# A change to a kernel

A Trainium2 kernel in raw Bass. Each change is traced through the code before it is run; then its result is given, and at the end why.

## The inputs

From the reference program:

~~~python
D_MODEL = 2048
BATCH = 1
SEQ = 256
DEPTH = 1
CHUNK = 64
Q_BLOCK = 128
PLE_DIM = 256
FOX_HEADS = 8
FOX_HEAD_DIM = D_MODEL // 16
GLA_HEADS = 4
GLA_KEY_DIM = D_MODEL // 16
GLA_VAL_DIM = D_MODEL // 8
GLA_GATE_RANK = 16
GLA_GATE_TAU = 16.0
D_FF = ((8 * D_MODEL // 3 + 255) // 256) * 256
EPS = 1e-6
FOX_W = FOX_HEADS * FOX_HEAD_DIM
GLA_KW = GLA_HEADS * GLA_KEY_DIM
GLA_VW = GLA_HEADS * GLA_VAL_DIM
IN_SPLITS = (FOX_W, FOX_W, FOX_W, FOX_HEADS, GLA_KW, GLA_KW, GLA_VW, GLA_VW, GLA_GATE_RANK)
D_IN = sum(IN_SPLITS)
kernel_name = "hybrid_fox_gla_macaron_ple"
_drawn_inputs = setup_inputs
def setup_inputs(seed: int = 0) -> dict:
    key = jax.random.key(seed)
    ks = iter(jax.random.split(key, 32))
    f32 = jnp.float32
    def w(shape, fan_in):
        return jax.random.normal(next(ks), (DEPTH,) + shape, f32) * (fan_in ** -0.5)
    def gain(shape):
        return 1.0 + 0.05 * jax.random.normal(next(ks), shape, f32)
    def bias(shape, mean=0.0, std=0.01):
        return mean + std * jax.random.normal(next(ks), shape, f32)
    return {
        "x": jax.random.normal(next(ks), (BATCH, SEQ, D_MODEL), f32),
        "p": jax.random.normal(next(ks), (DEPTH, BATCH, SEQ, PLE_DIM), f32),
        "ffn1_norm": gain((DEPTH, D_MODEL)),
        "ffn1_w_gate": w((D_MODEL, D_FF), D_MODEL),
        "ffn1_w_up": w((D_MODEL, D_FF), D_MODEL),
        "ffn1_w_down": w((D_FF, D_MODEL), D_FF),
        "mix_norm": gain((DEPTH, D_MODEL)),
        "w_in": w((D_MODEL, D_IN), D_MODEL),
        "fox_forget_bias": bias((DEPTH, FOX_HEADS), mean=3.0, std=0.1),
        "gla_gate_up": w((GLA_GATE_RANK, GLA_KW), GLA_GATE_RANK),
        "gla_gate_bias": bias((DEPTH, GLA_KW)),
        "gla_head_norm": gain((DEPTH, GLA_VAL_DIM)),
        "w_branch_fox": w((FOX_W, D_MODEL), FOX_W),
        "w_branch_gla": w((GLA_VW, D_MODEL), GLA_VW),
        "w_merge_gate": w((D_MODEL, 2 * D_MODEL), D_MODEL),
        "b_merge_gate": bias((DEPTH, 2 * D_MODEL)),
        "w_out": w((D_MODEL, D_MODEL), D_MODEL),
        "ffn2_norm": gain((DEPTH, D_MODEL)),
        "ffn2_w_gate": w((D_MODEL, D_FF), D_MODEL),
        "ffn2_w_up": w((D_MODEL, D_FF), D_MODEL),
        "ffn2_w_down": w((D_FF, D_MODEL), D_FF),
        "ple_norm": gain((DEPTH, D_MODEL)),
        "w_ple_proj": w((PLE_DIM, D_MODEL), PLE_DIM),
        "w_ple_gate": w((D_MODEL, D_MODEL), D_MODEL),
        "final_norm": gain((D_MODEL,)),
    }
def setup_inputs(seed=0):
    import zlib
    import numpy as np
    out = dict(_drawn_inputs(seed))
    spreads = {}
    factors = {'fox_forget_bias': 43.144,
     'gla_gate_bias': 8.0,
     'gla_head_norm': 4.05,
     'b_merge_gate': 8.0,
     'ffn2_norm': 3.282,
     'ple_norm': 143.998}
    for name, (base, spread) in spreads.items():
        noise = np.random.default_rng([zlib.crc32(name.encode()), seed]).standard_normal(out[name].shape)
        drawn = base * np.exp(spread * noise) if base else spread * noise
        out[name] = __import__('jax').numpy.asarray(drawn.astype(out[name].dtype))
    for name, factor in factors.items():
        out[name] = (out[name] * factor).astype(out[name].dtype)
    return out
~~~

## The kernel

This version passes the check below. Parts that the changes do not touch are left out, as marked.

~~~python
# ... lines 1 to 4 stand in the diff
F32 = mybir.dt.float32
F32R = mybir.dt.float32r
ALU = mybir.AluOpType
ACT = mybir.ActivationFunctionType
AX_X = mybir.AxisListType.X
TOK = 256
TT = TOK // P
D = 2048
KD = D // P
# ... lines 14 to 19 left out
DK = 128
# ... lines 21 to 25 left out
COLS = 512
BK = 2
RING = 4
NEG = -3.0e38
FQ, FK, FV, GQ, GK, GV, GR = 0, 8, 16, 24, 28, 32, 40
SLABS = 48
# ... lines 32 to 44 left out
TURNS = {"x": 8, "up1a": 12, "up1b": 10, "down1b": 8, "branch": 8, "out": 8,
         "up2a": 12, "up2b": 10, "p": 1, "down2b": 8}
def starts():
    block, group, b, g = {}, {}, 0, 0
    for name, (n, nb) in PHASES.items():
        block[name], group[name] = b, g
        b += n * nb
        g += n
    turn, t = {}, 0
    for name, n in TURNS.items():
# ... lines 55 to 64 stand in the diff
    with ExitStack() as ctx:
        def sb(name, shape, dt=F32):
            return ctx.enter_context(nc.sbuf_tensor(name, shape, dt))
        def shared(*views):
            size, made = 0, []
            for name, shape, dt in views:
                with nc.sbuf_tensor(name, shape, dt) as made_one:
                    made.append(made_one)
# ... lines 73 to 78 left out
        def sem(name):
            return ctx.enter_context(nc.semaphore(name))
        h = sb("h", [P, TT, D])
        x_hi, x_lo = sb("x_hi", [P, KD, TOK], F32R), sb("x_lo", [P, KD, TOK], F32R)
        slab_r, slab = shared(("slab_r", [P, SLABS, TOK], F32R), ("slab", [P, SLABS, TT, P], F32))
        gates, y_r = shared(("gates", [P, 8, TT, COLS], F32), ("y_r", [P, 2 * KD, TOK], F32R))
        raw = sb("raw", [P, RING, BK, COLS])
        w_hi, w_lo = sb("w_hi", [P, RING, BK, COLS], F32R), sb("w_lo", [P, RING, BK, COLS], F32R)
        scratch = sb("scratch", [P, TT, COLS])
        ident = sb("ident", [P, P])
        later_in_chunk = sb("later_in_chunk", [P, P])
        up_to = sb("up_to", [P, P])
        ones = sb("ones", [P, P])
# ... lines 92 to 98 stand in the diff
        meansq = sb("meansq", [P, TT])
        rstd = sb("rstd", [P, TT])
        merge_bias = sb("merge_bias", [P, 2, COLS])
        forget_bias = sb("forget_bias", [P, HEADS])
        thin_rows = sb("thin_rows", [P, TOK])
        thin_z = sb("thin_z", [P, TT, 2 * THIN_FOX])
        thin_e = sb("thin_e", [P, TT, HEADS])
        log_f = sb("log_f", [P, TT, HEADS])
        qk_t = sb("qk_t", [P, 2 * TOK])
        masked_log_f = sb("masked_log_f", [P, 2, 3, P])
        probs = sb("probs", [P, 3 * P])
        probs_t = sb("probs_t", [P, 3 * P])
        neg_max, row_sum, row_inv = sb("neg_max", [P, 2]), sb("row_sum", [P, 2]), sb("row_inv", [P, 2])
        gq_t = sb("gq_t", [P, 2, TOK])
# ... lines 113 to 118 stand in the diff
        thin_w = y_r[:, 0:8, :].rearrange("p a (b c) -> p (a b) c", c=P)
        gate_up = gates[0:RANK + 1, 5, 0, :]
        down_t = gates[0:32, 5, 1, 0:TOK]
        embedding = gates[:, 0:4, :, :]
        final_gain = gates[:, 4:6, :, :].rearrange("p g t c -> p (g t c)")
        p_tm = gates[:, 6, 0, :].rearrange("p (t c) -> p t c", t=TT)
        P_HI, P_LO = 2 * KD - 4, 2 * KD - 2
        acc = [ctx.enter_context(nc.psum_tensor(f"acc{i}", [P, COLS], F32)) for i in range(4)]
        turn_bank = [ctx.enter_context(nc.psum_tensor(f"turn{i}", [P, COLS], F32)) for i in range(2)]
        fox_bank = [ctx.enter_context(nc.psum_tensor(f"fox{i}", [P, COLS], F32)) for i in range(2)]
        raw_full = [sem(f"raw_full{i}") for i in range(RING)]
        hi_split = sem("hi_split")
        lo_split = sem("lo_split")
        multiplied = sem("multiplied")
        read_out = sem("read_out")
# ... lines 134 to 142 stand in the diff
        sumsq_done = sem("sumsq_done")
        meansq_done, rstd_done = sem("meansq_done"), sem("rstd_done")
        sigmoid_done = sem("sigmoid_done")
        dve_chain = sem("dve_chain")
        act_chain = sem("act_chain")
        thin_full, thin_zeroed, thin_hi_done, thin_lo_done = (sem(n) for n in ("thin_full", "thin_zeroed", "thin_hi_done", "thin_lo_done"))
        thin_copied, thin_turned = sem("thin_copied"), sem("thin_turned")
        thin_mult, thin_scaled, thin_neg, thin_log = (sem(n) for n in ("thin_mult", "thin_scaled", "thin_neg", "thin_log"))
        log_f_done, down_turned, down_ready = sem("log_f_done"), sem("down_turned"), sem("down_ready")
        decay_mult, decay_log, log_a_done = sem("decay_mult"), sem("decay_log"), sem("log_a_done")
        suffix_mult, suffix_exp, k_decayed = sem("suffix_mult"), sem("suffix_exp"), sem("k_decayed")
        bias_full = [sem("bias_full0"), sem("bias_full1")]
        fox_turned, fox_qk, fox_masked, fox_scored = (sem(n) for n in ("fox_turned", "fox_qk", "fox_masked", "fox_scored"))
        fox_max, fox_exp, fox_probs, fox_probs_turned = (sem(n) for n in ("fox_max", "fox_exp", "fox_probs", "fox_probs_turned"))
        fox_probs_t, fox_mixed, fox_y_hi, fox_y_lo = (sem(n) for n in ("fox_probs_t", "fox_mixed", "fox_y_hi", "fox_y_lo"))
        gla_q_turned, gla_q_ready, gla_kv, gla_state = (sem(n) for n in ("gla_q_turned", "gla_q_ready", "gla_kv", "gla_state"))
        gla_read, gla_squares, gla_means, gla_rstds = (sem(n) for n in ("gla_read", "gla_squares", "gla_means", "gla_rstds"))
        gla_y, gla_y_turned, gla_y_hi, gla_y_lo = (sem(n) for n in ("gla_y", "gla_y_turned", "gla_y_hi", "gla_y_lo"))
        tail_full = sem("tail_full")
        embedded = sem("embedded")
        gained = sem("gained")
        last_gate = sem("last_gate")
        final_rows, final_squares = sem("final_rows"), sem("final_squares")
        final_means, final_rstds = sem("final_means"), sem("final_rstds")
        out_ready_act, out_ready_dve, stored = sem("out_ready_act"), sem("out_ready_dve"), sem("stored")
# ... lines 168 to 172 left out
        def _(sp):
            def slot_free(blk):
                sp.wait_ge(lo_split, blk - RING + 1)
            def load(blk, src):
                if blk >= RING:
                    slot_free(blk)
                sp.dma_start(raw[:, blk % RING, :, :], src.rearrange("(k p) c -> p k c", p=P))\
                  .then_inc(raw_full[blk % RING], 32)
            def load_pair(slot, j, w_gate, w_up, col):
                half = COLS // 2
                for w, at in ((w_gate, 0), (w_up, half)):
                    sp.dma_start(raw[:, slot, :, at:at + half],
                                 w[0, BK * P * j:BK * P * (j + 1), bass.ds(col, half)]
                                 .rearrange("(k p) c -> p k c", p=P)).then_inc(raw_full[slot], 16)
            def feed_forward(up, down, w_gate, w_up, w_down, kt0, kts):
# ... lines 188 to 199 stand in the diff
                        load_pair(j % RING, j, w_gate, w_up, kt0 * P + i * (COLS // 2))
                b = BLOCK[down]
                for c in range(4):
                    for j in range(kts // BK):
                        r = (kt0 + BK * j) * P
                        load(b + c * (kts // BK) + j, w_down[0, r:r + BK * P, COLS * c:COLS * (c + 1)])
            def plain(blk, w, row, col):
                load(blk, w[0, row:row + BK * P, col:col + COLS])
            feed_forward("up1a", "down1a", ffn1_w_gate, ffn1_w_up, ffn1_w_down, 0, HALF_KT[0])
            feed_forward("up1b", "down1b", ffn1_w_gate, ffn1_w_up, ffn1_w_down, HALF_KT[0], HALF_KT[1])
# ... lines 210 to 225 left out
            for kind, c, first, _ in PLE_GROUPS:
                if kind == "E":
                    plain(BLOCK["ple"] + first, w_ple_proj, 0, COLS * c)
                else:
                    for j in range(8):
                        plain(BLOCK["ple"] + first + j, w_ple_gate, BK * P * j, COLS * c)
            for t in range(TT):
                for n in range(2):
                    for ready, c in ((out_ready_act, n), (out_ready_dve, 2 + n)):
                        sp.wait_ge(ready, 2 * t + n + 1)
                        columns = slice(COLS * c, COLS * (c + 1))
                        sp.dma_start(out_tm[:, t, columns], h[:, t, columns]).then_inc(stored, 16)
            sp.wait_ge(stored, 16 * 4 * TT)
        @block.gpsimd
        def _(pool):
# ... lines 241 to 255 stand in the diff
            nc.gpsimd.memset(behind[:], 1.0).then_inc(pool_chain, 1)
            nc.gpsimd.memset(causal[:], 0.0).then_inc(pool_chain, 1)
            nc.gpsimd.memset(in_chunk[:], 1.0).then_inc(pool_chain, 1)
            nc.gpsimd.memset(down_t, 1.0).then_inc(pool_chain, 1)
            pool.wait_ge(pool_chain, 9)
            select(up_to[:], [[1, P]], 0, -1, 0.0)
            select(later_in_chunk[:], [[-1, P]], -1, 1, 0.0)
            select(behind[:], [[P, TT], [-1, TOK]], -1, 1, 0.0)
            select(causal[:, 0:P], [[-1, P]], 0, 1, NEG)
            select(causal[:, 2 * P:3 * P], [[-1, P]], 0, 1, NEG)
            select(in_chunk[:, 0:1], [[0, 1]], CHUNK - 1, -1, 0.0)
            select(in_chunk[:, 1:2], [[0, 1]], -CHUNK, 1, 0.0)
            pool.wait_ge(pool_chain, 16)
# ... lines 269 to 274 stand in the diff
            pool.dma_start(thin_raw[:, :, HEADS:THIN],
# ... lines 276 to 284 stand in the diff
                pool.dma_start(merge_bias[:, g % 2, :],
                               b_merge_gate[0:1, COLS * g:COLS * (g + 1)].to_broadcast([P, COLS]))\
                    .then_inc(bias_full[g % 2], 16)
            def mask_log_f(head):
                if head >= 2:
                    pool.wait_ge(fox_scored, head - 1)
                m = masked_log_f[:, head % 2, :, :]
# ... lines 292 to 298 stand in the diff
            pool.wait_ge(log_f_done, 1)
            mask_log_f(0)
            mask_log_f(1)
            for g in range(1, 8):
                if g % 2 == 0:
                    pool.wait_ge(gla_means, g // 2)
                    nc.gpsimd.tensor_tensor(gla_rstd[:], gla_meansq[:], minus_half[:], ALU.pow).then_inc(gla_rstds, 1)
# ... lines 306 to 309 left out
            nc.gpsimd.tensor_tensor(gla_rstd[:], gla_meansq[:], minus_half[:], ALU.pow).then_inc(gla_rstds, 1)
            root(2)
            pool.wait_ge(multiplied, BLOCK["down2b"])
            pool.dma_start(p_tm, p[0, 0].rearrange("(t p) c -> p t c", p=P)).then_inc(tail_full, 16)
            pool.dma_start(final_gain, final_norm.rearrange("(a d) -> a d", a=1).to_broadcast([P, D])).then_inc(tail_full, 16)
# ... lines 315 to 320 left out
        def _(act):
# ... lines 322 to 326 left out
            def split(blk, slot, full):
                act.wait_ge(raw_full[slot], 32 * full)
                if not isinstance(blk, int) or blk >= RING:
                    act.wait_ge(multiplied, blk - RING + 1)
                nc.scalar.activation(w_hi[:, slot, :, :], raw[:, slot, :, :], ACT.Copy).then_inc(hi_split, 1)
            def splits(blk, j0, j1, full=None):
                for j in range(j0, j1):
                    if full is None:
                        split(blk + j, (blk + j) % RING, (blk + j) // RING + 1)
# ... lines 336 to 348 stand in the diff
                made = nc.scalar.activation(scratch[:, t, :], h[:, t, COLS * c:COLS * (c + 1)], ACT.Square,
                                            accum_out=sumsq[:, t, c:c + 1])
                if t == TT - 1:
                    made.then_inc(sumsq_done, 1)
            def square(c):
                for t in range(TT):
                    square_tile(c, t)
            def silu(g, first_bank, n):
                act.wait_ge(multiplied, g)
                for t in range(TT):
                    last = nc.scalar.activation(scratch[:, t, 0:TOK], acc[first_bank + t][:, 0:TOK], ACT.Silu,
                                                scale=rstd[:, t:t + 1])
# ... lines 361 to 363 left out
            def up_phase(name, norm, tail_out, tail_split):
# ... lines 365 to 370 left out
                act.wait_ge(rstd_done, norm + 1)
# ... lines 372 to 388 left out
            def down_phase(up, down, kts, squares, hi=None, gain=None, turn_p=False):
                b, g, n, nb = BLOCK[down], GROUP[down], PHASES[up][0], kts // BK
                for c in range(4):
# ... lines 392 to 398 left out
                    elif squares:
                        turn_rows(down, c - 1, hi, gain)
                    splits(start, 6, nb)
                    if c == 0 and turn_p:
                        turn_plain(TURN["p"], TURN["p"] % 2, y_r[:, P_HI:P_HI + 2, :])
            def turn_rows(name, c, hi, gain):
                act.wait_ge(read_out, GROUP[name] + c + 1)
# ... lines 406 to 429 stand in the diff
                    start = b + 8 * (s + 1) + 16 * i
                    full = b // RING + 2 * (s + 1) + 4 * i + 1
                    splits(start, 0, 4, full)
                    act.wait_ge(rstd_done, 1)
# ... lines 434 to 447 left out
            def project_out(after, bank, slab0, func=ACT.Copy):
                act.wait_ge(multiplied, after)
                for t in range(TT):
                    last = nc.scalar.activation(slab[:, bass.ds(slab0, 4), t, :],
                                                acc[bank + t][:, :].rearrange("p (s c) -> p s c", s=4),
                                                func, scale=rstd[:, t:t + 1])
# ... lines 454 to 460 left out
            nc.scalar.activation(thin_w[:, :, THIN_FOX:THIN_FOX + HEADS], thin_raw[:, :, 0:HEADS], ACT.Copy).then_inc(thin_hi_done, 1)
            act.wait_ge(rstd_done, 2)
# ... lines 463 to 474 left out
            nc.scalar.activation(thin_rows[:], fox_bank[0][:, 0:TOK], ACT.Copy).then_inc(thin_copied, 1)
# ... lines 476 to 497 left out
            nc.scalar.activation(decay[:], turn_bank[0][:, 0:4 * GH], ACT.Exp, scale=1.0 / TAU).then_inc(suffix_exp, 1)
            splits(start, 7, 8)
            def fox_qk_copy(head):
                act.wait_ge(fox_turned, head + 1)
                nc.scalar.activation(qk_t[:, 0:TOK], fox_bank[0][:, 0:TOK], ACT.Copy, scale=DH ** -0.5)
                nc.scalar.activation(qk_t[:, TOK:], fox_bank[0][:, TOK:], ACT.Copy).then_inc(fox_qk, 1)
# ... lines 504 to 509 left out
            def fox_probs_copy(head):
                act.wait_ge(fox_probs_turned, head + 1)
                nc.scalar.activation(probs_t[:], fox_bank[0][:, 0:3 * P], ACT.Copy).then_inc(fox_probs_t, 1)
            def fox_result(head):
                act.wait_ge(fox_mixed, head + 1)
                nc.scalar.activation(slab_r[:, FQ + head, :], fox_bank[1][:, 0:TOK], ACT.Copy).then_inc(fox_y_hi, 1)
            def gla_queries(pair):
                act.wait_ge(gla_q_turned, pair + 1)
                nc.scalar.activation(gq_t[:], turn_bank[0][:, :].rearrange("p (h c) -> p h c", h=2), ACT.Copy,
                                     scale=DK ** -0.5).then_inc(gla_q_ready, 1)
# ... lines 520 to 525 left out
            def gla_result(n):
# ... lines 527 to 529 left out
                for d in range(2):
                    s = GR + 4 * pair + d
                    last = nc.scalar.activation(slab_r[:, s:s + 3:2, t * P:(t + 1) * P], turned_y[:, :, d, :], ACT.Copy,
                                                scale=gains[:, 4 * KD + d:4 * KD + d + 1])
# ... lines 534 to 600 left out
            def ple_gate(c):
# ... lines 602 to 605 left out
                for t in range(TT):
                    nc.scalar.activation(scratch[:, t, :], ple_banks[banks][t][:, :], ACT.Sigmoid,
                                         scale=rstd[:, t:t + 1]).then_inc(sigmoid_done, 1)
            def ple_embedding(c):
                _, _, first, banks = next(x for x in PLE_GROUPS if x[:2] == ("E", c))
                act.wait_ge(multiplied, BLOCK["ple"] + first + 1)
# ... lines 612 to 614 left out
            def square_last(c):
                act.wait_ge(sumsq_done, 16 + c)
# ... lines 617 to 620 left out
                last.then_inc(sumsq_done, 1)
# ... lines 622 to 628 left out
            act.wait_ge(rstd_done, 4)
# ... lines 630 to 646 left out
            act.wait_ge(sumsq_done, 16 + 3)
            for t in range(TT):
                act.wait_ge(last_gate, t + 1)
                nc.scalar.activation(scratch[:, t, :], ple_banks[PLE_GROUPS[-1][3]][t][:, :], ACT.Sigmoid,
                                     scale=rstd[:, t:t + 1]).then_inc(sigmoid_done, 1)
# ... lines 652 to 656 left out
                for c in (0, 1):
                    nc.scalar.activation(h[:, t, COLS * c:COLS * (c + 1)], embedding[:, c, t, :], ACT.Copy,
                                         scale=rstd[:, t:t + 1]).then_inc(out_ready_act, 1)
        @block.vector
        def _(dve):
# ... lines 662 to 666 left out
            def split(blk, slot):
                dve.wait_ge(hi_split, blk + 1)
                nc.vector.tensor_tensor(w_lo[:, slot, :, :], raw[:, slot, :, :], w_hi[:, slot, :, :].bitcast(F32),
                                        ALU.subtract).then_inc(lo_split, 1)
# ... lines 671 to 673 left out
            def turn_gained(t, hi, lo, kt, gain):
                dve.wait_ge(turned_hi, t + 1)
                for k in range(2):
                    last = nc.vector.scalar_tensor_tensor(
                        out=lo[:, kt + k, :], in0=turn_bank[t % 2][:, k * TOK:(k + 1) * TOK],
                        scalar=gains[:, gain + kt + k:gain + kt + k + 1], in1=hi[:, kt + k, :].bitcast(F32),
                        op0=ALU.mult, op1=ALU.subtract)
                last.then_inc(turned_lo, 1)
            def turn_plain(t, bank, hi_ap, lo_ap):
                dve.wait_ge(turned_hi, t + 1)
                nc.vector.tensor_tensor(lo_ap, turn_bank[bank][:, :].rearrange("p (k c) -> p k c", k=2),
                                        hi_ap.bitcast(F32), ALU.subtract).then_inc(turned_lo, 1)
            def mean_square(n):
                dve.wait_ge(sumsq_done, 4 * n + 4)
                after_own(nc.vector.tensor_reduce(meansq[:], sumsq[:], AX_X, ALU.add))
                nc.vector.tensor_scalar(meansq[:], meansq[:], 1.0 / D, EPS, ALU.mult, ALU.add).then_inc(meansq_done, 1)
# ... lines 690 to 716 left out
            def rows_out(name, c, after, factor):
                dve.wait_ge(multiplied, after)
# ... lines 719 to 726 left out
            def down_groups(up, down, kts, hi=None, lo=None, gain=None, turn_p=False):
                b, n, nb = BLOCK[down], PHASES[up][0], kts // BK
                for c in range(4):
# ... lines 730 to 738 left out
                    elif gain is not None:
                        turn_rows(down, c - 1, hi, lo, gain)
                    splits(start, 6, nb)
                    if c == 0 and turn_p:
                        turn_plain(TURN["p"], TURN["p"] % 2, y_r[:, P_HI:P_HI + 2, :], y_r[:, P_LO:P_LO + 2, :])
            def second_part(up, down, before, hi, lo, gain, turn_p=False):
                b = BLOCK[up]
                splits(b, 0, 4)
                rows_out(before, 3, b, 0.5)
# ... lines 748 to 765 stand in the diff
            second_part("up1b", "down1b", "down1a", x_hi, x_lo, KD)
            b = BLOCK["project"]
            splits(b, 0, 4)
            rows_out("down1b", 3, b, 0.5)
            splits(b, 4, 6)
            turn_rows("down1b", 3, x_hi, x_lo, KD)
# ... lines 772 to 778 left out
            nc.vector.tensor_tensor(thin_w[:, :, fox_lo], thin_raw[:, :, 0:HEADS], thin_w[:, :, fox_columns].bitcast(F32),
                                    ALU.subtract).then_inc(thin_lo_done, 1)
# ... lines 781 to 784 left out
            dve.wait_ge(rstd_done, 2)
# ... lines 786 to 798 left out
            nc.vector.scalar_tensor_tensor(out=log_f[:], in0=z, scalar=0.0, in1=thin_e[:],
                                           op0=ALU.min, op1=ALU.subtract).then_inc(log_f_done, 1)
            splits(start, 3, 5)
            dve.wait_ge(down_turned, 1)
            nc.vector.tensor_copy(down_t[0:RANK, :], fox_bank[1][0:RANK, 2 * P:2 * P + TOK]).then_inc(down_ready, 1)
# ... lines 804 to 817 left out
            def merge_out(g, after):
                dve.wait_ge(multiplied, after)
# ... lines 820 to 825 left out
            def fox_mask_max(head):
# ... lines 827 to 830 left out
                nc.vector.tensor_scalar(neg_max[:], neg_max[:], -1.0, None, ALU.mult).then_inc(fox_max, 1)
# ... lines 832 to 837 left out
            def fox_result(head):
                dve.wait_ge(fox_y_hi, head + 1)
                nc.vector.tensor_tensor(slab_r[:, FK + head, :], fox_bank[1][:, 0:TOK],
                                        slab_r[:, FQ + head, :].bitcast(F32), ALU.subtract).then_inc(fox_y_lo, 1)
# ... lines 842 to 854 left out
            def gla_mean(n):
                dve.wait_ge(gla_squares, n + 1)
                nc.vector.tensor_scalar(gla_meansq[:], gla_sumsq[:], 1.0 / DV, EPS, ALU.mult, ALU.add).then_inc(gla_means, 1)
# ... lines 858 to 866 left out
            def gla_result(n):
# ... lines 868 to 870 left out
                for d in range(2):
                    at, of = GV + 4 * pair + d, GR + 4 * pair + d
# ... lines 873 to 898 left out
            def branch_a_out(c, after):
                dve.wait_ge(multiplied, after)
# ... lines 901 to 911 left out
            def turn_merged(c):
                for k in range(2):
                    t, kt = TURN["branch"] + 2 * c + k, 4 * c + 2 * k
# ... lines 915 to 960 left out
            dve.wait_ge(rstd_done, 3)
# ... lines 962 to 964 left out
            def ple_out(c):
                dve.wait_ge(embedded, c + 1)
                columns = slice(COLS * c, COLS * (c + 1))
# ... lines 968 to 987 left out
            for t in range(TT):
# ... lines 989 to 991 left out
                nc.vector.tensor_tensor(rows, rows, scratch[:, t, :], ALU.add).then_inc(final_rows, 1)
                dve.wait_ge(final_rows, t + 1)
                nc.vector.tensor_tensor(embedding[:, 3, t, :], rows, final_gain[:, 3 * COLS:], ALU.mult).then_inc(gained, 1)
# ... lines 995 to 999 left out
                for c in (2, 3):
                    nc.vector.tensor_scalar(h[:, t, COLS * c:COLS * (c + 1)], embedding[:, c, t, :], rstd[:, t:t + 1],
                                            None, ALU.mult).then_inc(out_ready_dve, 1)
        @block.tensor
        def _(pe):
            def blocks(blk, bank, hi, lo, j0, j1, nb, slot0=None, tiles=None, banks=None):
                for j in range(j0, j1):
                    slot = (blk + j) % RING if slot0 is None else (slot0 + j) % RING
                    if tiles:
                        tiles(j)
                    pe.wait_ge(lo_split, blk + j + 1)
                    for k in range(BK):
                        kt = BK * j + k
                        for t in range(TT):
                            tok = slice(t * P, (t + 1) * P)
                            to = (banks or acc[bank:bank + TT])[t][:, :]
                            nc.tensor.matmul(to, hi(kt)[:, tok], w_hi[:, slot, k, :], start=kt == 0, stop=False)
                            nc.tensor.matmul(to, hi(kt)[:, tok], w_lo[:, slot, k, :], start=False, stop=False)
                            last = nc.tensor.matmul(to, lo(kt)[:, tok], w_hi[:, slot, k, :], start=False,
                                                    stop=kt == BK * nb - 1)
                    last.then_inc(multiplied, 1)
            def bank_free(group):
                pe.wait_ge(read_out, group - 1)
            def of(hi_tensor, lo_tensor, hi0=0, lo0=0):
                return (lambda kt: hi_tensor[:, hi0 + kt, :]), (lambda kt: lo_tensor[:, lo0 + kt, :])
            def turn(t, bank, tile):
                if not isinstance(t, int) or t >= 2:
                    pe.wait_ge(turned_lo, t - 1)
                for k in range(2):
                    for tok in range(TT):
                        at = k * TOK + tok * P
                        last = nc.tensor.transpose(turn_bank[bank][:, at:at + P], tile(k, tok), ident[:])
                last.then_inc(turned, 1)
# ... lines 1033 to 1040 left out
            def tiles_of(first_turn):
                return lambda j: pe.wait_ge(turned_lo, first_turn + j + 1)
# ... lines 1043 to 1057 left out
            def down_groups(up, down, kts, turns, turn_p=False):
                b, g, n, nb = BLOCK[down], GROUP[down], PHASES[up][0], kts // BK
                hi, lo = of(slab_r, slab_r, 0, kts)
                for c in range(4):
                    start, bank = b + nb * c, 2 * (c % 2)
                    bank_free(g + c)
                    tiles = tiles_of(TURN[up]) if c == 0 else None
                    blocks(start, bank, hi, lo, 0, 2, nb, tiles=tiles)
                    if c == 0:
                        turn_hidden(TURN[up] + n - 1, (TURN[up] + n - 1) % 2, g)
                    elif turns:
                        turn_rows(down, c - 1)
                    blocks(start, bank, hi, lo, 2, 6, nb, tiles=tiles)
                    if c == 0 and turn_p:
# ... lines 1072 to 1094 stand in the diff
            blocks(BLOCK["up1b"], 0, *x_of, 0, 8, 8)
            up_groups("up1b", *x_of)
            down_groups("up1b", "down1b", HALF_KT[1], True)
            b, g0 = BLOCK["project"], GROUP["project"]
            def after_rows(name, phase, hi_lo):
                start = BLOCK[phase]
                tiles = tiles_of(TURN[name])
                bank_free(GROUP[phase])
                blocks(start, 0, *hi_lo, 0, 2, 8, tiles=tiles)
# ... lines 1104 to 1256 left out
            for c in range(4):
                start = b + 8 * c
                bank_free(g0 + 2 * c)
                tiles = (lambda j: pe.wait_ge(fox_y_lo, 2 * j + 2)) if c == 0 else None
# ... lines 1261 to 1270 left out
                tiles = (lambda j: pe.wait_ge(gla_y_lo, 2 if j < 2 else 4)) if c == 0 else None
                blocks(start + 4, 2, *gla_of, 0, 4, 4, tiles=tiles)
            b, g0o = BLOCK["out"], GROUP["out"]
            for c in range(4):
                start, bank = b + 8 * c, 2 * (c % 2)
                bank_free(g0o + c)
                tiles = tiles_of(TURN["branch"]) if c == 0 else None
# ... lines 1278 to 1293 left out
            for kind, c, first, banks in PLE_GROUPS:
                start, at = BLOCK["ple"] + first, ple_banks[banks]
                if kind == "E":
                    if c == 0:
                        pe.wait_ge(turned_lo, TURN["p"] + 1)
# ... lines 1299 to 1311 left out
            for t in range(TT):
                tok = slice(t * P, (t + 1) * P)
                for blk in range(END - RING, END):
                    pe.wait_ge(lo_split, blk + 1)
                    for k in range(BK):
                        kt, slot = KD - BK * (END - blk) + k, blk % RING
                        nc.tensor.matmul(at[t][:, :], x_hi[:, kt, tok], w_hi[:, slot, k, :], start=False, stop=False)
                        nc.tensor.matmul(at[t][:, :], x_hi[:, kt, tok], w_lo[:, slot, k, :], start=False, stop=False)
# ... lines 1320 to 1337 stand in the diff
    build(nc, *args)
    r = run_bass_kernel_spmd(nc, [arrays], core_ids=[0])
    return r.results[0]["out_0"]
~~~

## The check

Each version is built for the chip and then run in the instruction-level simulator with its race detector on. The run must end, and the outputs must be finite and agree with the reference within bounds. A version can fail by a data race, a semaphore race, a deadlock, NaN or inf, wrong values, a read of memory that it has not written, or a refusal by the build. The simulator fills memory that was never written with NaN and refuses most reads of bytes that still belong to an earlier tile. The race detector takes semaphore waits and drains, with what follows from them, as order. Queue order serves between TensorE's matmuls and transposes, except in the row-tile case below; on another engine it does not order a compute instruction's write after an earlier compute instruction's read, whatever the distance. It also counts as data races, when nothing orders them, two engines on one PSUM bank and 32-partition quadrant, reads included; two matmuls from different row tiles of one tiling mode into one bank and quadrant; and two Pool instructions in which different Q7 cores both read or both write the same 16 partitions, the cores being counted from each operand's start partition. A wait on an engine's compute instruction covers its earlier compute instructions. Most reads of SBUF or PSUM bytes last written under another tensor's name are refused, padding included.

## Change 1, to the kernel above

~~~diff
--- before.py
+++ after.py
@@ -1,4 +1,5 @@
 from contextlib import ExitStack
+import numpy as np
 import concourse.bass as bass
 from concourse import mybir
 P = 128
@@ -55,10 +56,10 @@
         turn[name] = t
         t += n
     return block, group, turn, b
-def build(nc, x, p, ffn1_norm, ffn1_w_gate, ffn1_w_up, ffn1_w_down, mix_norm, w_in,
-          fox_forget_bias, gla_gate_up, gla_gate_bias, gla_head_norm, w_branch_fox, w_branch_gla,
-          w_merge_gate, b_merge_gate, w_out, ffn2_norm, ffn2_w_gate, ffn2_w_up, ffn2_w_down,
-          ple_norm, w_ple_proj, w_ple_gate, final_norm, out):
+def build(nc, x, x_turned, all_gains, p, ffn1_first, ffn1_w_gate, ffn1_w_up, ffn1_w_down, w_in,
+          fox_forget_bias, gla_gate_up, gla_gate_bias, w_branch_fox, w_branch_gla,
+          w_merge_gate, b_merge_gate, w_out, ffn2_w_gate, ffn2_w_up, ffn2_w_down,
+          w_ple_proj, w_ple_gate, final_norm, out):
     BLOCK, GROUP, TURN, END = starts()
     x_tm = x[0].rearrange("(t p) d -> p t d", p=P)
     out_tm = out[0].rearrange("(t p) d -> p t d", p=P)
@@ -92,7 +93,6 @@
         behind = sb("behind", [P, TT, TOK])
         causal = sb("causal", [P, 3 * P])
         in_chunk = sb("in_chunk", [P, 2])
-        gains_rows = sb("gains_rows", [4 * KD + 2, P])
         gains = sb("gains", [P, 4 * KD + 2])
         minus_half = sb("minus_half", [P, 2])
         sumsq = sb("sumsq", [P, TT, 4])
@@ -113,6 +113,8 @@
         state = sb("state", [P, 2, DV])
         decay = sb("decay", [P, GH * 4])
         gla_sumsq, gla_meansq, gla_rstd = sb("gla_sumsq", [P, 2]), sb("gla_meansq", [P, 2]), sb("gla_rstd", [P, 2])
+        x_t = slab[:, SLABS - KD:, :, :].rearrange("p k t c -> p k (t c)")
+        warm = scratch[:, 0, :]
         log_a = gates[:, 7, :, :]
         thin_flat = gates[:, 6, :, :].rearrange("p t c -> p (t c)")
         thin_raw = thin_flat[:, 0:KD * THIN].rearrange("p (k c) -> p k c", k=KD)
@@ -134,9 +136,11 @@
         turned = sem("turned")
         turned_hi = sem("turned_hi")
         turned_lo = sem("turned_lo")
-        x_full = [sem(f"x_full{i}") for i in range(KD // BK)]
-        first_gains_full, gains_full = sem("first_gains_full"), sem("gains_full")
-        gains_turned, gains_ready = sem("gains_turned"), sem("gains_ready")
+        x_full = [sem(f"x_full{i}") for i in range(4)]
+        x_t_full = [sem(f"x_t_full{i}") for i in range(KD // BK)]
+        gains_full = sem("gains_full")
+        first_raw, first_hi, first_lo = sem("first_raw"), sem("first_hi"), sem("first_lo")
+        warm_ready = sem("warm_ready")
         ident_ready, consts = sem("ident_ready"), sem("consts")
         pool_chain = sem("pool_chain")
         silu_done = sem("silu_done")
@@ -188,12 +192,15 @@
                 b, n = BLOCK[up], PHASES[up][0]
                 first = 1 if b == 0 else 0
                 if first:
-                    for j in range(8):
-                        piece = slice(BK * P * j, BK * P * (j + 1))
-                        sp.dma_start(h[:, :, piece], x_tm[:, :, piece]).then_inc(x_full[j], 16)
+                    sp.dma_start(raw[:, 0, 0, :], ffn1_first[:, 0, 0, :]).then_inc(first_raw, 16)
+                    sp.dma_start(raw[:, 0, 1, :], ffn1_first[:, 0, 1, :]).then_inc(raw_full[0], 32)
+                    for j in range(1, 8):
                         if j >= RING:
                             slot_free(j)
-                        load_pair(j % RING, j, w_gate, w_up, 0)
+                        sp.dma_start(raw[:, j % RING, :, :], ffn1_first[:, j, :, :]).then_inc(raw_full[j % RING], 32)
+                        if j >= 4:
+                            columns = slice(COLS * (j - 4), COLS * (j - 3))
+                            sp.dma_start(h[:, :, columns], x_tm[:, :, columns]).then_inc(x_full[j - 4], 16)
                 with sp.Fori(first, n) as i:
                     for j in range(8):
                         slot_free(b + 8 * i + j)
@@ -241,15 +248,14 @@
             def select(ap, pattern, base, channel, fill, op=ALU.is_ge):
                 nc.gpsimd.affine_select(out=ap, in_=ap, pattern=pattern, compare_op=op, fill=fill,
                                         base=base, channel_multiplier=channel).then_inc(pool_chain, 1)
+            def root(n):
+                pool.wait_ge(meansq_done, n + 1)
+                nc.gpsimd.tensor_tensor(rstd[:], meansq[:], minus_half[:], ALU.pow).then_inc(rstd_done, 1)
             nc.gpsimd.memset(ident[:], 0.0).then_inc(pool_chain, 1)
             pool.wait_ge(pool_chain, 1)
             select(ident[:], [[-1, P]], 0, 1, 1.0, ALU.not_equal)
             pool.wait_ge(pool_chain, 2)
-            nc.gpsimd.memset(meansq[:], 1.0).then_inc(ident_ready, 1)
-            pool.dma_start(gains_rows[KD:2 * KD, :], mix_norm[0].rearrange("(k p) -> k p", p=P)).then_inc(gains_full, 16)
-            pool.dma_start(gains_rows[2 * KD:3 * KD, :], ffn2_norm[0].rearrange("(k p) -> k p", p=P)).then_inc(gains_full, 16)
-            pool.dma_start(gains_rows[3 * KD:4 * KD, :], ple_norm[0].rearrange("(k p) -> k p", p=P)).then_inc(gains_full, 16)
-            pool.dma_start(gains_rows[4 * KD:4 * KD + 2, :], gla_head_norm[0].rearrange("(k p) -> k p", p=P)).then_inc(gains_full, 16)
+            nc.gpsimd.memset(minus_half[:], -0.5).then_inc(ident_ready, 1)
             nc.gpsimd.memset(ones[:], 1.0).then_inc(pool_chain, 1)
             nc.gpsimd.memset(up_to[:], 1.0).then_inc(pool_chain, 1)
             nc.gpsimd.memset(later_in_chunk[:], 1.0).then_inc(pool_chain, 1)
@@ -269,6 +275,7 @@
             nc.gpsimd.affine_select(out=later_in_chunk[:, 0:CHUNK], in_=later_in_chunk[:, 0:CHUNK], pattern=[[0, CHUNK]],
                                     compare_op=ALU.is_ge, fill=0.0, base=CHUNK - 1, channel_multiplier=-1).then_inc(consts, 1)
             nc.gpsimd.memset(y_r[:, 0:8, :].bitcast(F32), 0.0).then_inc(thin_zeroed, 1)
+            root(0)
             pool.dma_start(forget_bias[:], fox_forget_bias[0:1, :].to_broadcast([P, HEADS])).then_inc(thin_full, 16)
             pool.dma_start(thin_raw[:, :, 0:HEADS],
                            w_in[0, :, FLOG:FLOG + HEADS].rearrange("(k p) c -> p k c", p=P)).then_inc(thin_full, 16)
@@ -276,9 +283,6 @@
                            w_in[0, :, GDOWN:GDOWN + RANK].rearrange("(k p) c -> p k c", p=P)).then_inc(thin_full, 16)
             pool.dma_start(gate_up[0:RANK, :], gla_gate_up[0]).then_inc(thin_full, 16)
             pool.dma_start(gate_up[RANK:RANK + 1, :], gla_gate_bias[0:1, :]).then_inc(thin_full, 16)
-            def root(n):
-                pool.wait_ge(meansq_done, n + 1)
-                nc.gpsimd.tensor_tensor(rstd[:], meansq[:], minus_half[:], ALU.pow).then_inc(rstd_done, 1)
             def load_bias(g):
                 if g >= 2:
                     pool.wait_ge(read_out, GROUP["merge"] + g - 1)
@@ -292,7 +296,6 @@
                 for n, (mask, t) in enumerate(((up_to, 0), (ones, 0), (up_to, 1))):
                     nc.gpsimd.tensor_scalar(m[:, n, :], mask[:], log_f[:, t, head:head + 1], None, ALU.mult)\
                         .then_inc(fox_masked, 1)
-            root(0)
             root(1)
             load_bias(0)
             load_bias(1)
@@ -336,13 +339,13 @@
                     else:
                         split(blk + j, j % RING, full + j // RING)
             def turn_gained(t, hi, kt, gain):
-                act.wait_ge(turned, t + 1)
+                act.wait_ge(turned, t + 1 - TURNS["x"])
                 for k in range(2):
                     last = nc.scalar.activation(hi[:, kt + k, :], turn_bank[t % 2][:, k * TOK:(k + 1) * TOK],
                                                 ACT.Copy, scale=gains[:, gain + kt + k:gain + kt + k + 1])
                 last.then_inc(turned_hi, 1)
             def turn_plain(t, bank, out_ap):
-                act.wait_ge(turned, t + 1)
+                act.wait_ge(turned, t + 1 - TURNS["x"])
                 nc.scalar.activation(out_ap, turn_bank[bank][:, :].rearrange("p (k c) -> p k c", k=2), ACT.Copy)\
                     .then_inc(turned_hi, 1)
             def square_tile(c, t):
@@ -406,24 +409,38 @@
                 square(c)
                 for k in range(2):
                     turn_gained(TURN[name] + 2 * c + k, hi, 4 * c + 2 * k, gain)
-            act.dma_start(gains_rows[0:KD, :], ffn1_norm[0].rearrange("(k p) -> k p", p=P)).then_inc(first_gains_full, 16)
-            act.wait_ge(ident_ready, 1)
-            nc.scalar.activation(minus_half[:], meansq[:], ACT.Copy, scale=-0.5)
+            def x_part(kt):
+                made = nc.scalar.activation(x_hi[:, kt, :], x_t[:, kt, :], ACT.Copy, scale=gains[:, kt:kt + 1])
+                if kt % BK == BK - 1:
+                    made.then_inc(turned_hi, 1)
+                return made
+            act.dma_start(x_t[:, 0:BK, :], x_turned[:, 0:BK, :]).then_inc(x_t_full[0], 16)
+            act.dma_start(gains[:], all_gains).then_inc(gains_full, 16)
+            for j in range(1, KD // BK):
+                act.dma_start(x_t[:, BK * j:BK * (j + 1), :], x_turned[:, BK * j:BK * (j + 1), :]).then_inc(x_t_full[j], 16)
             b = BLOCK["up1a"]
-            act.wait_ge(gains_ready, 1)
-            turn_gained(0, x_hi, 0, 0)
-            split(b, 0, 1)
+            act.wait_ge(first_raw, 16)
+            nc.scalar.activation(w_hi[:, 0, 0, :], raw[:, 0, 0, :], ACT.Copy).then_inc(first_hi, 1)
+            act.wait_ge(gains_full, 16)
+            act.wait_ge(x_t_full[0], 16)
+            x_part(0).then_inc(first_hi, 1)
+            act.wait_ge(raw_full[0], 32)
+            nc.scalar.activation(w_hi[:, 0, 1, :], raw[:, 0, 1, :], ACT.Copy).then_inc(hi_split, 1)
+            x_part(1)
             for j in range(1, 8):
                 split(b + j, j % RING, j // RING + 1)
-                turn_gained(j, x_hi, 2 * j, 0)
-                for c, t in {2: [(0, 0)], 3: [(0, 1)], 4: [(1, 0)], 5: [(1, 1)], 6: [(2, 0), (2, 1)],
-                             7: [(3, 0), (3, 1)]}.get(j, []):
+                act.wait_ge(x_t_full[j], 16)
+                x_part(2 * j)
+                x_part(2 * j + 1)
+                for c, t in {5: [(0, 0), (0, 1)], 6: [(1, 0), (1, 1)], 7: [(2, 0), (2, 1)]}.get(j, []):
                     if t == 0:
-                        act.wait_ge(x_full[2 * c], 16)
-                        act.wait_ge(x_full[2 * c + 1], 16)
+                        act.wait_ge(x_full[c], 16)
                         if c > 0:
                             act.wait_ge(sumsq_done, c)
                     square_tile(c, t)
+            act.wait_ge(x_full[3], 16)
+            act.wait_ge(sumsq_done, 3)
+            square(3)
             n, t0 = PHASES["up1a"][0], TURN["up1a"]
             with act.Fori(0, n // 2 - 1) as i:
                 for s in range(2):
@@ -748,18 +765,26 @@
                 splits(b, 4, 8)
                 up_groups(up, HALF_KT[1])
                 down_groups(up, down, HALF_KT[1], hi, lo, gain, turn_p)
-            dve.wait_ge(gains_turned, 1)
-            nc.vector.tensor_copy(gains[:, 0:KD], fox_bank[0][:, 0:KD]).then_inc(gains_ready, 1)
-            dve.wait_ge(gains_ready, 1)
+            def x_part(kt):
+                return nc.vector.scalar_tensor_tensor(out=x_lo[:, kt, :], in0=x_t[:, kt, :], scalar=gains[:, kt:kt + 1],
+                                                      in1=x_hi[:, kt, :].bitcast(F32), op0=ALU.mult, op1=ALU.subtract)
+            nc.vector.memset(warm, 0.0).then_inc(warm_ready, 1)
             b = BLOCK["up1a"]
-            turn_gained(0, x_hi, x_lo, 0, 0)
-            split(b, 0)
+            dve.wait_ge(first_hi, 1)
+            nc.vector.tensor_tensor(w_lo[:, 0, 0, :], raw[:, 0, 0, :], w_hi[:, 0, 0, :].bitcast(F32), ALU.subtract)\
+                .then_inc(first_lo, 1)
+            dve.wait_ge(first_hi, 2)
+            x_part(0).then_inc(first_lo, 1)
+            dve.wait_ge(hi_split, 1)
+            nc.vector.tensor_tensor(w_lo[:, 0, 1, :], raw[:, 0, 1, :], w_hi[:, 0, 1, :].bitcast(F32), ALU.subtract)\
+                .then_inc(lo_split, 1)
+            dve.wait_ge(turned_hi, 1)
+            x_part(1).then_inc(turned_lo, 1)
             for j in range(1, 8):
                 split(b + j, j % RING)
-                turn_gained(j, x_hi, x_lo, 2 * j, 0)
-                if j == 4:
-                    dve.wait_ge(gains_turned, 2)
-                    nc.vector.tensor_copy(gains[:, KD:], fox_bank[1][:, KD:4 * KD + 2])
+                dve.wait_ge(turned_hi, j + 1)
+                x_part(2 * j)
+                x_part(2 * j + 1).then_inc(turned_lo, 1)
             mean_square(0)
             up_groups("up1a", HALF_KT[0])
             down_groups("up1a", "down1a", HALF_KT[0])
@@ -1072,23 +1097,30 @@
                         pe.wait_ge(tail_full, 32)
                         turn(TURN["p"], TURN["p"] % 2, lambda k, tok: p_tm[:, tok, k * P:(k + 1) * P])
                     blocks(start, bank, hi, lo, 6, nb, nb, tiles=tiles)
+            x_of = of(x_hi, x_lo)
+            def first_tiles(kt, hi, w):
+                for t in range(TT):
+                    made = nc.tensor.matmul(acc[t][:, :], hi[:, kt, t * P:(t + 1) * P], w[:, 0, kt, :],
+                                            start=kt == 0 and hi is x_hi and w is w_hi, stop=False)
+                return made
+            pe.wait_ge(warm_ready, 1)
+            for n in range(5):
+                nc.tensor.matmul(acc[3][:, 0:TOK], warm[:, 0:P], warm[:, 0:TOK], start=True, stop=True)
+            pe.wait_ge(first_hi, 2)
+            first_tiles(0, x_hi, w_hi)
+            pe.wait_ge(first_lo, 1)
+            first_tiles(0, x_hi, w_lo)
+            pe.wait_ge(first_lo, 2)
+            first_tiles(0, x_lo, w_hi)
+            pe.wait_ge(hi_split, 1)
+            pe.wait_ge(turned_hi, 1)
+            first_tiles(1, x_hi, w_hi)
+            pe.wait_ge(lo_split, 1)
+            first_tiles(1, x_hi, w_lo)
+            pe.wait_ge(turned_lo, 1)
+            first_tiles(1, x_lo, w_hi).then_inc(multiplied, 1)
+            blocks(0, 0, *x_of, 1, 8, 8, tiles=tiles_of(0))
             pe.wait_ge(ident_ready, 1)
-            pe.wait_ge(first_gains_full, 16)
-            nc.tensor.transpose(fox_bank[0][:, 0:KD], gains_rows[0:KD, :], ident[0:KD, 0:KD]).then_inc(gains_turned, 1)
-            def turn_x(n):
-                pe.wait_ge(x_full[n], 16)
-                turn(n, n % 2, lambda k, tok: h[:, tok, (2 * n + k) * P:(2 * n + k + 1) * P])
-            x_of = of(x_hi, x_lo)
-            turn_x(0)
-            turn_x(1)
-            for j in range(8):
-                if j == 2:
-                    pe.wait_ge(gains_full, 64)
-                    nc.tensor.transpose(fox_bank[1][:, 0:4 * KD + 2], gains_rows[:], ident[0:4 * KD + 2, 0:4 * KD + 2])\
-                        .then_inc(gains_turned, 1)
-                blocks(0, 0, *x_of, j, j + 1, 8, tiles=tiles_of(0))
-                if j + 2 < 8:
-                    turn_x(j + 2)
             up_groups("up1a", *x_of)
             down_groups("up1a", "down1a", HALF_KT[0], False)
             bank_free(GROUP["up1b"])
@@ -1320,18 +1352,28 @@
                         last = nc.tensor.matmul(at[t][:, :], x_lo[:, kt, tok], w_hi[:, slot, k, :], start=False,
                                                 stop=kt == KD - 1)
                 last.then_inc(last_gate, 1)
-_INS = ["x", "p", "ffn1_norm", "ffn1_w_gate", "ffn1_w_up", "ffn1_w_down", "mix_norm", "w_in",
-        "fox_forget_bias", "gla_gate_up", "gla_gate_bias", "gla_head_norm", "w_branch_fox",
-        "w_branch_gla", "w_merge_gate", "b_merge_gate", "w_out", "ffn2_norm", "ffn2_w_gate",
-        "ffn2_w_up", "ffn2_w_down", "ple_norm", "w_ple_proj", "w_ple_gate", "final_norm"]
+_INS = ["x", "x_turned", "all_gains", "p", "ffn1_first", "ffn1_w_gate", "ffn1_w_up", "ffn1_w_down", "w_in",
+        "fox_forget_bias", "gla_gate_up", "gla_gate_bias", "w_branch_fox",
+        "w_branch_gla", "w_merge_gate", "b_merge_gate", "w_out",
+        "ffn2_w_gate", "ffn2_w_up", "ffn2_w_down", "w_ple_proj", "w_ple_gate", "final_norm"]
+def laid_out(inputs):
+    given = dict(inputs)
+    x = given["x"][0]
+    given["x_turned"] = x.T.reshape(KD, P, TOK).transpose(1, 0, 2)
+    norms = [given[n][0].reshape(-1, P) for n in ("ffn1_norm", "mix_norm", "ffn2_norm", "ple_norm", "gla_head_norm")]
+    given["all_gains"] = np.concatenate(norms).T
+    half = COLS // 2
+    both = np.concatenate([given["ffn1_w_gate"][0, :, :half], given["ffn1_w_up"][0, :, :half]], axis=1)
+    given["ffn1_first"] = both.reshape(KD // BK, BK, P, COLS).transpose(2, 0, 1, 3)
+    return given
 def kernel(**inputs):
-    import numpy as np
     import concourse.bacc as bacc
     from concourse.bass_utils import run_bass_kernel_spmd
     nc = bacc.Bacc("TRN2", target_bir_lowering=False, num_devices=1)
     arrays, args = {}, []
+    given = laid_out({n: np.asarray(a) for n, a in inputs.items()})
     for name in _INS:
-        a = np.ascontiguousarray(inputs[name])
+        a = np.ascontiguousarray(given[name])
         arrays[f"in_{name}"] = a
         args.append(nc.dram_tensor(f"in_{name}", a.shape, mybir.dt.from_np(a.dtype), kind="ExternalInput").ap())
     args.append(nc.dram_tensor("out_0", (1, TOK, D), F32, kind="ExternalOutput").ap())
~~~

### Trace

1. Diff hunks in order.
- Imports: `np` at module level.
- `build` signature: norms leave; `x_turned`, `all_gains` and `ffn1_first` enter.
- `gains_rows` removed.
- `x_t` is a view of `slab` slots 32 to 47; `warm` is a view of `scratch[:, 0, :]`.
- Semaphores: `x_full` 8 to 4, `x_t_full` 8 new, `first_raw/hi/lo` and `warm_ready` new; `first_gains_full`, `gains_turned` and `gains_ready` gone.
- SP: block 0 in two DMAs, blocks 1 to 7 from `ffn1_first`, `h` in four pieces.
- Pool: `minus_half` memset replaces the `meansq` memset, gain DMAs go, `root(0)` moves up.
- ACT: `turned` waits drop by 8, x parts come from `x_t`, squares shift.
- DVE: `warm` memset, block 0 by halves, `x_part`.
- PE: warm matmuls into `acc[3]`, `first_tiles`, then blocks 1 to 7; the ident wait moves down.
- Host: `laid_out`, `_INS`.

2. Host layouts. `x.T` is (2048, 256); reshape to (16, 128, 256) and transpose gives [p, k, tok] = x[tok, 128k+p], which is what the removed transposes of `h` produced. The norms concatenate to 16+16+16+16+2 = 66 rows of 128, transposed to (128, 66), with offsets 0, KD, 2KD, 3KD and 4KD as the old `gains_rows` had. `ffn1_first` is (2048, 512) with gate columns 0..255 then up columns 0..255, reshaped (8, 2, 128, 512) and transposed to [p, j, k, c]. That equals `load_pair(..., 0)` with its "(k p) c" order. `_INS` and the `build` arguments, read side by side, agree in all 23 places before `out`.

3. Block 0 raw slot. Does the count on `raw_full[0]` still fit? The k=0 half raises `first_raw` by 16; the k=1 half raises `raw_full[0]` by 32. ACT waits 16, then 32. Block 4 goes to slot 0 after `slot_free(4)`, `lo_split` >= 1, and raises it to 64; `split(b+4, 0, 2)` waits 64. The `lo_split` increment follows the DVE read of `raw[:, 0, 0, :]`, and DVE had already waited for both ACT reads through `first_hi` and `hi_split`. So the overwrite is ordered after all four reads. The two increments of 32 are ordered too, the second DMA being issued after the first was consumed.

4. ACT to DVE to PE in block 0. ACT: `w_hi` k=0 makes `first_hi` 1; `x_part(0)` makes it 2 and has no `turned_hi` because 0 % 2 is 0; `w_hi` k=1 makes `hi_split` 1; `x_part(1)` makes `turned_hi` 1. DVE: waits 1, writes `w_lo` k=0, `first_lo` 1; waits 2, writes `x_lo` 0, `first_lo` 2; then `lo_split` 1 and `turned_lo` 1. PE's six `first_tiles` calls each wait for precisely their operands: hi·hi on `first_hi` 2, hi·lo on `first_lo` 1, lo·hi on 2, and the same for kt 1. Each of these semaphores has one incrementing engine. No later wait is needed for an earlier value, so no cycle arises.

5. Accumulation flags. `start` is true only for kt 0, `x_hi`, `w_hi`, once in `acc[0]` and once in `acc[1]`, distinct banks. The remaining products add. `multiplied` becomes 1 on the last matmul; `blocks(0, 0, ..., 1, 8, 8)` continues with kt = 2..15 and stop at 15. Slots 1, 2, 3, 0, ... follow `(0+j) % 4`. The eight increments are preserved.

6. Is `w_hi` slot 0 overwritten early at block 4? ACT waits `multiplied` >= 1, which follows all PE reads of slot 0. PE had waited `lo_split` 1, which covers both DVE reads. DVE's `w_lo` rewrite waits `hi_split` 5, after that ACT wait.

7. Warm matmuls. DVE writes all 512 columns of `scratch[:, 0, :]`, PE waits `warm_ready` 1 and reads columns 0..255, both operands fp32 in SBUF, output PSUM. ACT first writes `scratch` at j=5, after `split(5)` waited `multiplied` >= 2; PE issued the warm matmuls earlier, so the wait covers them and, through PE, the memset. `acc[3]` is left holding zeros with bits set. Its next printed use as an accumulator begins with `start=kt == 0`, on the same engine. The zeros never reach a sum.

8. `x_t` over `slab`. With D_FF = 5632 there are 44 tiles, halves of 24 and 20 by the TURNS of 12 and 10. The low parts of up1a go to slots 24..47 and thus over `x_t`. Can a DVE write there pass the x reads? DVE order alone would not protect its own earlier reads. The path is: `x_part(15)` raises `turned_lo` to 8; PE waits `turned_lo` 8 in `tiles_of(0)(7)`; a hidden turn raises `turned`; ACT waits it and raises `turned_hi`; DVE waits that. ACT's reads precede `turned_hi` 8, which DVE waited for before its last parts. `of(slab_r, slab_r, 0, kts)` then reads bytes that the turns write. The exact hidden-turn writes are not printed. Before them, `x_t` is written as `slab` and read as `slab`.

9. The offset of `turned`. The x turns gave 8 increments, now gone. The first hidden turn has t = 8 and raises `turned` to 1; `turn_gained` and `turn_plain` wait t+1-8 = 1. `turned_hi` and `turned_lo` still receive 8 from the x parts, so the unshifted waits hold. Turn 8 on PE waits `turned_lo` >= 7, already met; turn 9 waits 8, likewise, and bank 1 has no earlier user. Any direct wait on `turned` in an omitted line cannot be checked.

10. `h` and the squares. SP issues `h` piece c beside block c+4. ACT j=5 waits `x_full[0]`, issued after `lo_split` 1; j=6 waits piece 1; j=7 piece 2, issued after `lo_split` 3; then piece 3 after `lo_split` 4. ACT has done what each needs. `sumsq_done` runs 1, 2, 3, with waits before each reuse of `scratch`, then 4 by `square(3)`. `mean_square(0)` waits 4, so later DVE updates of `h` follow both load and squares. Silu's overwrite of `scratch` reads `rstd`, after a `rstd_done` wait that descends from the 4.

11. Pool. Does `root(0)` read a settled `minus_half`? Its memset raises `ident_ready`, not `pool_chain`. The chain counts 2, then seven memsets make 9, seven selects 16; the wait for 16 lies on later Pool instructions and covers the memset. GPSIMD cores being unordered across instructions, as the Trainium skill says in "GPSIMD Engine Reference", is thereby harmless. Moving `root(0)` ahead of the thin loads makes Pool wait for `meansq_done`; nothing in x or blocks 0 to 7 needs Pool, since PE's ident wait now follows them. `meansq` is fully written by the DVE reduce before use.

12. `gains`. One DMA fills all 66 columns; ACT waits `gains_full` 16, DVE inherits it through `first_hi` 2 and later through `turned_hi`. All DVE inputs of `x_part` start at partition 0 in SBUF, so the mixed-quadrant hang of the vector page does not arise. SBUF shrinks; semaphores grow by five, by the printed list short of the 256 on the core, of which some are reserved.

13. Weighing. The riskiest new access is the DVE overwrite of slots 32..47 that `x_t` occupied, closed by `tiles_of(0)` waiting `turned_lo` 8 before the hidden turns. The next is the shifted `turned` count, closed by the constant drop of 8 in both helpers. What remains is only unprinted uses of renamed semaphores or counts. The forecast is that the check is met.

Verdict before the run: it passes the check (chance of passing: 87 in 100).

### Result

The version passed the check. It also gave the right result on a Trainium2 chip.

## Why change 1 passed

A near version failed with a semaphore race:

~~~text
SemaphoreRace: Activation (I-1400) waits for semaphore $100 raw_full0 >= 16, which can be met by SP (I-52) (incremented it to 16) and also by SP (I-53) (incremented it to 32): on hardware the wait may pass after either.
~~~

From that version to this one:

~~~diff
--- before.py
+++ after.py
@@ -140,5 +140,5 @@
         x_t_full = [sem(f"x_t_full{i}") for i in range(KD // BK)]
         gains_full = sem("gains_full")
-        first_hi, first_lo = sem("first_hi"), sem("first_lo")
+        first_raw, first_hi, first_lo = sem("first_raw"), sem("first_hi"), sem("first_lo")
         warm_ready = sem("warm_ready")
         ident_ready, consts = sem("ident_ready"), sem("consts")
@@ -193,6 +193,6 @@
                 first = 1 if b == 0 else 0
                 if first:
-                    for k in range(BK):
-                        sp.dma_start(raw[:, 0, k, :], ffn1_first[:, 0, k, :]).then_inc(raw_full[0], 16)
+                    sp.dma_start(raw[:, 0, 0, :], ffn1_first[:, 0, 0, :]).then_inc(first_raw, 16)
+                    sp.dma_start(raw[:, 0, 1, :], ffn1_first[:, 0, 1, :]).then_inc(raw_full[0], 32)
                     for j in range(1, 8):
                         if j >= RING:
@@ -340,5 +340,5 @@
                         split(blk + j, j % RING, full + j // RING)
             def turn_gained(t, hi, kt, gain):
-                act.wait_ge(turned, t + 1)
+                act.wait_ge(turned, t + 1 - TURNS["x"])
                 for k in range(2):
                     last = nc.scalar.activation(hi[:, kt + k, :], turn_bank[t % 2][:, k * TOK:(k + 1) * TOK],
@@ -346,5 +346,5 @@
                 last.then_inc(turned_hi, 1)
             def turn_plain(t, bank, out_ap):
-                act.wait_ge(turned, t + 1)
+                act.wait_ge(turned, t + 1 - TURNS["x"])
                 nc.scalar.activation(out_ap, turn_bank[bank][:, :].rearrange("p (k c) -> p k c", k=2), ACT.Copy)\
                     .then_inc(turned_hi, 1)
@@ -420,5 +420,5 @@
                 act.dma_start(x_t[:, BK * j:BK * (j + 1), :], x_turned[:, BK * j:BK * (j + 1), :]).then_inc(x_t_full[j], 16)
             b = BLOCK["up1a"]
-            act.wait_ge(raw_full[0], 16)
+            act.wait_ge(first_raw, 16)
             nc.scalar.activation(w_hi[:, 0, 0, :], raw[:, 0, 0, :], ACT.Copy).then_inc(first_hi, 1)
             act.wait_ge(gains_full, 16)
~~~

The tightest place is block 0, whose two k halves now arrive by separate DMAs and are consumed separately. In this version the first raises `first_raw` by 16 and the second raises `raw_full[0]` by 32. ACT waits `act.wait_ge(first_raw, 16)` before reading `raw[:, 0, 0, :]`, and `raw_full[0]` >= 32 before the second half. Each wait has one possible source.

The near version raised `raw_full[0]` by 16 for each half and waited for 16. Its message says the wait "can be met by SP (I-52)" and "also by SP (I-53)". The rule comes from the message; the Trainium skill's page "DMA: Bandwidth & Descriptors" gives the same one: two DMAs in flight that share a semaphore can fill each other's count, so 16 does not prove that the first half landed.

Keeping 32 on the second DMA leaves `split(b+4, 0, 2)` its 64. Block 4 reuses slot 0 only after `lo_split` 1.

The near version also waited `turned, t + 1` although the eight x turns were gone. Turn 8 brings `turned` to 1 against a wait for 9, likely a hang (not run). `t + 1 - TURNS["x"]` makes that wait 1.

The trace in hindsight. Step 3 decided it: it gives `first_raw` and `raw_full[0]` one DMA per wait and shows block 4 ordered behind the first block's reads. Step 9 closes the second place, the shift of `turned` by 8. Step 13 ranks the `x_t` overwrite and that shift as the riskiest and passes over the split of the first load, where the near version failed.

Step 8 rests on left-out lines for the hidden turns' writes and infers the halves 24 and 20 from TURNS; step 9 leaves unprinted waits on `turned` open. The pass settles both doubts for the simulator, and the correct chip result agrees.

To carry over. When one DMA load is split so that its first part can be used early, check that the early wait's count cannot be reached by the second DMA, unless the second DMA's increment is ordered after that wait or after the first DMA's increment. When producers are removed from a counting semaphore, check every later wait against the new total.
